# A change to a kernel

A Trainium2 kernel in Tile. Each change is traced through the code before it is run; then its result is given, and at the end why.

## The inputs

From the reference program:

~~~python
D_MODEL = 2048
BATCH = 1
SEQ = 256
DEPTH = 1
HEAD_DIM = 128
N_HEADS = D_MODEL // HEAD_DIM
N_HEADS_SB = N_HEADS // 2
N_HEADS_DIL = N_HEADS - N_HEADS_SB
D_SB = N_HEADS_SB * HEAD_DIM
D_DIL = N_HEADS_DIL * HEAD_DIM
QKV_WIDTH = 3 * (D_SB + D_DIL)
DILATED_BRANCHES = ((128, 1), (512, 4), (2048, 16))
QUERY_BLOCK = 128
D_FF = 5504
CONV_WIDTH = 3
ROPE_THETA = 10000.0
RMS_EPS = 1e-6
kernel_name = 'hybrid_stickbreaking_dilated_convffn_layer'
_drawn_inputs = setup_inputs
def setup_inputs(seed: int = 0) -> dict:
    key = jax.random.key(seed)
    ks = jax.random.split(key, 16)
    f32 = jnp.float32
    def gain(k, n):
        return 1.0 + 0.05 * jax.random.normal(k, (DEPTH, n), f32)
    return {
        'x': jax.random.normal(ks[0], (BATCH, SEQ, D_MODEL), f32),
        'pre_mix_gain': gain(ks[1], D_MODEL),
        'post_mix_gain': gain(ks[2], D_MODEL),
        'pre_ffn_gain': gain(ks[3], D_MODEL),
        'post_ffn_gain': gain(ks[4], D_MODEL),
        'w_in': jax.random.normal(ks[5], (DEPTH, D_MODEL, QKV_WIDTH), f32) * D_MODEL ** -0.5,
        'sb_out_gain': gain(ks[6], D_SB),
        'dil_out_gain': gain(ks[7], D_DIL),
        'w_out': jax.random.normal(ks[8], (DEPTH, D_SB + D_DIL, D_MODEL), f32) * (D_SB + D_DIL) ** -0.5,
        'w_up': jax.random.normal(ks[9], (DEPTH, D_MODEL, 2 * D_FF), f32) * D_MODEL ** -0.5,
        'conv_w': jax.random.normal(ks[10], (DEPTH, CONV_WIDTH, 2 * D_FF), f32) * CONV_WIDTH ** -0.5,
        'conv_b': 0.02 * jax.random.normal(ks[11], (DEPTH, 2 * D_FF), f32),
        'w_down': jax.random.normal(ks[12], (DEPTH, D_FF, D_MODEL), f32) * D_FF ** -0.5,
    }
def setup_inputs(seed=0):
    import zlib
    import numpy as np
    out = dict(_drawn_inputs(seed))
    spreads = {}
    factors = {'conv_b': 3.435}
    for name, (base, spread) in spreads.items():
        noise = np.random.default_rng([zlib.crc32(name.encode()), seed]).standard_normal(out[name].shape)
        drawn = base * np.exp(spread * noise) if base else spread * noise
        out[name] = __import__('jax').numpy.asarray(drawn.astype(out[name].dtype))
    for name, factor in factors.items():
        out[name] = (out[name] * factor).astype(out[name].dtype)
    return out
~~~

## The kernel

This version passes the check below.

~~~python
from contextlib import ExitStack
import numpy as np
import concourse.bass as bass
import concourse.tile as tile
from concourse import mybir
from concourse._compat import with_exitstack
F32 = mybir.dt.float32
F32R = mybir.dt.float32r
BF16 = mybir.dt.bfloat16
AF = mybir.ActivationFunctionType
ALU = mybir.AluOpType
PSUM = bass.MemoryType.PSUM
P = 128
D = 2048
S = 256
KT = D // P
NH = 16
DFF = 5504
FT = DFF // P
EPS = 1e-6
RAW_BUFS = 5
SCALE = 128.0 ** -0.5
NEG = -1e30
C_ID, C_TRI, C_LNC, C_COS, C_SIN, C_MSK, C_END = 0, 128, 256, 640, 896, 1152, 1280
P_PRE, P_HEAD, P_FFN, P_CW, P_CB, P_END = 0, 16, 32, 48, 48 + 258, 48 + 258 + 86
@with_exitstack
def layer_kernel(ctx: ExitStack, tc: tile.TileContext, a, out: bass.AP):
    nc = tc.nc
    V, A, T, G = nc.vector, nc.scalar, nc.tensor, nc.gpsimd
    cpool = ctx.enter_context(tc.tile_pool(name="cpool", bufs=1))
    wpool = ctx.enter_context(tc.tile_pool(name="wpool", bufs=3))
    small = ctx.enter_context(tc.tile_pool(name="small", bufs=4))
    ps_mm = ctx.enter_context(tc.tile_pool(name="ps_mm", bufs=4, space=PSUM))
    ps_at = ctx.enter_context(tc.tile_pool(name="ps_at", bufs=4, space=PSUM))
    HALF = 1024
    def load(src, w):
        raws = []
        for lo in range(0, w, HALF):
            n = min(HALF, w - lo)
            raw = wpool.tile([P, n], F32, tag="raw", name="raw", bufs=RAW_BUFS, padded_shape=[P, HALF])
            nc.sync.dma_start(raw, src[:, lo:lo + n])
            raws.append(raw)
        return raws
    def split(raws):
        parts = []
        for raw in raws:
            n = raw.shape[1]
            wh = wpool.tile([P, n], F32R, tag="wh", name="wh", bufs=4, padded_shape=[P, HALF])
            wl = wpool.tile([P, n], F32R, tag="wl", name="wl", bufs=4, padded_shape=[P, HALF])
            A.copy(wh, raw)
            V.tensor_tensor(wl, raw, wh.bitcast(F32), op=ALU.subtract)
            parts.append((wh, wl))
        return parts
    def mm_stationary(ps, parts, hi, lo):
        for i, (wh, wl) in enumerate(parts):
            for j in range(8):
                k = 8 * i + j
                ws = wh[:, j * P:(j + 1) * P]
                T.matmul(ps, ws, hi[:, k, :], start=(k == 0), stop=False)
                T.matmul(ps, ws, lo[:, k, :], start=False, stop=False)
            for j in range(8):
                k = 8 * i + j
                T.matmul(ps, wl[:, j * P:(j + 1) * P], hi[:, k, :], start=False, stop=(k == KT - 1))
    def mm_moving(ps, parts, hi, lo, k0, first, last):
        for i, (wh, wl) in enumerate(parts):
            n = wh.shape[1] // 512
            for t in range(2):
                ts = slice(t * P, (t + 1) * P)
                for j in range(n):
                    k = k0 + 2 * i + j
                    ws = wh[:, j * 512:(j + 1) * 512]
                    T.matmul(ps[t], hi[:, k, ts], ws, start=(first and i == 0 and j == 0), stop=False)
                    T.matmul(ps[t], lo[:, k, ts], ws, start=False, stop=False)
                for j in range(n):
                    k = k0 + 2 * i + j
                    T.matmul(ps[t], hi[:, k, ts], wl[:, j * 512:(j + 1) * 512], start=False,
                             stop=(last and i == len(parts) - 1 and j == n - 1))
    def rstd_of(v, n):
        l = small.tile([P, n], F32, tag=f"rl{n}", name="rl")
        A.activation(l, v, AF.Ln)
        r0 = small.tile([P, n], F32, tag=f"r0{n}", name="r0")
        A.activation(r0, l, AF.Exp, scale=-0.5)
        q = small.tile([P, n], F32, tag=f"rq{n}", name="rq")
        V.tensor_tensor(q, r0, r0, op=ALU.mult)
        V.tensor_tensor(q, q, v, op=ALU.mult)
        V.tensor_scalar(q, q, -0.5, 1.5, op0=ALU.mult, op1=ALU.add)
        r = small.tile([P, n], F32, tag=f"rr{n}", name="rr")
        V.tensor_tensor(r, r0, q, op=ALU.mult)
        return r
    chunks = []
    for g in range(4):
        for kq in range(4):
            chunks.append(("v", g, kq, a["w_v"][g, kq], 2048))
        for h in range(4 * g, 4 * g + 4):
            for s in range(2):
                chunks.append(("qk", h, s, a["w_qk"][h, s], 2048))
    for c0, c1 in ((0, 1), (2, 3)):
        for c, kqs in ((c0, (0, 1, 2)), (c1, (0, 1, 2)), (c0, (3,)), (c1, (3,))) if c0 == 0 else ((2, (0, 1, 2, 3)), (3, (0, 1, 2, 3))):
            for kq in kqs:
                chunks.append(("out", c, kq, a["w_o"][c, kq], 2048))
    for j in range(FT):
        for s in range(2):
            chunks.append(("up", j, s, a["w_up"][j, s], 2048))
    NDK = (FT + 3) // 4
    for c in range(4):
        for kq in range(NDK):
            n = min(4, FT - 4 * kq)
            chunks.append(("down", c, kq, a["w_dn"][c, :, kq * 2048:kq * 2048 + n * 512], n * 512))
    raws, parts_of = {}, {}
    LOADS, SPLITS = 2, 1
    def ahead(i):
        while len(raws) < min(len(chunks), i + 1 + LOADS):
            j = len(raws)
            raws[j] = load(chunks[j][3], chunks[j][4])
        while len(parts_of) < min(len(chunks), i + 1 + SPLITS):
            j = len(parts_of)
            parts_of[j] = split(raws[j])
        return parts_of[i]
    par = cpool.tile([P, P_END], F32, name="par")
    A.dma_start(par, a["par"])
    cst = cpool.tile([P, C_END], F32, name="cst")
    x1 = cpool.tile([P, 2, D], F32, name="x1")
    hT = [cpool.tile([P, KT, S], F32R, tag=f"hT{i}", name=f"hT{i}") for i in range(2)]
    ident = cst[:, C_ID:C_ID + P]
    phA = tc.tile_pool(name="phA", bufs=2)
    apool = phA.__enter__()
    mix = [apool.tile([P, NH, S], F32R, name=f"mix{i}", bufs=1) for i in range(2)]
    mg = apool.tile([P, 2, D], F32, name="mg", bufs=1)
    gbc = apool.tile([P, D], F32, name="gbc", bufs=1)
    raws[0] = None
    for p4 in range(4):
        xt = wpool.tile([P, 4, S], F32, tag="raw", name="xt", bufs=RAW_BUFS)
        nc.sync.dma_start(xt, a["xT"][:, p4 * 4 * S:(p4 + 1) * 4 * S].rearrange("p (k s) -> p k s", k=4))
        if p4 == 0:
            raws[0] = load(chunks[0][3], chunks[0][4])
        for j in range(4):
            k = 4 * p4 + j
            gp = par[:, P_PRE + k:P_PRE + k + 1]
            A.activation(hT[0][:, k, :], xt[:, j, :], AF.Copy, scale=gp)
            V.scalar_tensor_tensor(hT[1][:, k, :], xt[:, j, :], gp, hT[0][:, k, :].bitcast(F32), op0=ALU.mult, op1=ALU.subtract)
    A.dma_start(cst, a["cst"])
    A.dma_start(x1, a["x"].rearrange("(t p) d -> p t d", p=P))
    negones = cpool.tile([P, P], F32, name="negones")
    G.memset(negones, -1.0)
    ones = cpool.tile([P, P], F32, name="ones")
    G.memset(ones, 1.0)
    idb = cpool.tile([P, P], BF16, name="idb")
    mskb = cpool.tile([P, P], BF16, name="mskb")
    G.tensor_copy(idb, ident)
    G.tensor_copy(mskb, cst[:, C_MSK:C_MSK + P])
    ss = small.tile([P, 2], F32, tag="ssx", name="ssx", bufs=1)
    for t in range(2):
        A.activation(mg[:, t, :], x1[:, t, :], AF.Square, accum_out=ss[:, t:t + 1])
    v0 = small.tile([P, 2], F32, tag="vx", name="vx", bufs=1)
    V.tensor_scalar(v0, ss, 1.0 / D, EPS, op0=ALU.mult, op1=ALU.add)
    r0_ = rstd_of(v0, 2)
    rstd1 = cpool.tile([P, 2], F32, name="rstd1")
    V.tensor_copy(rstd1, r0_)
    def along_rows(r, name):
        ps = ps_at.tile([P, S], F32, tag="at", name=name)
        for t in range(2):
            dg = small.tile([P, P], F32, tag="diag", name="diag", bufs=1)
            V.tensor_scalar(dg, ident, r[:, t:t + 1], None, op0=ALU.mult)
            T.matmul(ps[:, t * P:(t + 1) * P], ones, dg, start=True, stop=True)
        return ps
    rB = apool.tile([P, 2, S], F32, name="rB", bufs=1)
    rps = along_rows(rstd1, "rps")
    V.tensor_scalar(rB[:, 0, :], rps, SCALE, None, op0=ALU.mult)
    V.tensor_copy(rB[:, 1, :], rps)
    cosR = apool.tile([P, 2, S], F32, name="cosR", bufs=1)
    sinR = apool.tile([P, 2, S], F32, name="sinR", bufs=1)
    for s in range(2):
        V.tensor_tensor(cosR[:, s, :], cst[:, C_COS:C_COS + S], rB[:, s, :], op=ALU.mult)
        V.tensor_tensor(sinR[:, s, :], cst[:, C_SIN:C_SIN + S], rB[:, s, :], op=ALU.mult)
    vts = {}
    def finish_head(h, at, den):
        vt = vts[h // 4]
        hc = slice((h % 4) * P, (h % 4 + 1) * P)
        po = ps_at.tile([P, 2, P], F32, tag="at", name="po")
        T.matmul(po[:, 0, :], at[:, 0:P], vt[:, 0, hc], start=True, stop=True)
        T.matmul(po[:, 1, :], at[:, P:2 * P], vt[:, 0, hc], start=True, stop=False)
        T.matmul(po[:, 1, :], at[:, 2 * P:3 * P], vt[:, 1, hc], start=False, stop=True)
        hs = small.tile([P, 2], F32, tag="hs", name="hs")
        for t in range(2):
            jk = apool.tile([P, P], F32, tag="jk", name="jk")
            A.activation(jk, po[:, t, :], AF.Square, accum_out=hs[:, t:t + 1])
        v = small.tile([P, 2], F32, tag="hv", name="hv")
        if den is None:
            V.tensor_scalar(v, hs, 1.0 / P, EPS, op0=ALU.mult, op1=ALU.add)
        else:
            e2 = small.tile([P, 2], F32, tag="e2", name="e2")
            V.scalar_tensor_tensor(e2, den, EPS, den, op0=ALU.mult, op1=ALU.mult)
            V.scalar_tensor_tensor(v, hs, 1.0 / P, e2, op0=ALU.mult, op1=ALU.add)
        r = rstd_of(v, 2)
        on = apool.tile([P, 2, P], F32, tag="on", name="on")
        for t in range(2):
            V.tensor_scalar(on[:, t, :], po[:, t, :], r[:, t:t + 1], None, op0=ALU.mult)
        yield
        pt = ps_at.tile([P, S], F32, tag="at", name="pt")
        for t in range(2):
            T.transpose(pt[:, t * P:(t + 1) * P], on[:, t, :], ident)
        gp = par[:, P_HEAD + h:P_HEAD + h + 1]
        A.activation(mix[0][:, h, :], pt, AF.Copy, scale=gp)
        V.scalar_tensor_tensor(mix[1][:, h, :], pt, gp, mix[0][:, h, :].bitcast(F32), op0=ALU.mult, op1=ALU.subtract)
    def stick_head(h, ps):
        qk = apool.tile([P, 2, S], F32, tag="qk", name="qk", bufs=3)
        V.tensor_tensor(qk, ps, rB, op=ALU.mult)
        yield
        z = ps_at.tile([P, 3 * P], F32, tag="at", name="z")
        T.matmul(z[:, 0:S], qk[:, 1, 0:P], qk[:, 0, :], start=True, stop=False, skip_group_check=True)
        T.matmul(z[:, S:3 * P], qk[:, 1, P:S], qk[:, 0, P:S], start=False, stop=False, skip_group_check=True)
        T.matmul(z[:, 0:P], idb, mskb, start=False, stop=False, skip_group_check=True)
        T.matmul(z[:, S:3 * P], idb, mskb, start=False, stop=True, skip_group_check=True)
        e = apool.tile([P, 3 * P], F32, tag="t15", name="e", bufs=3)
        A.activation(e, z, AF.Abs)
        A.activation(e, e, AF.Exp, scale=-1.0)
        A.activation(e, e, AF.Ln, bias=1.0)
        sp = apool.tile([P, 3 * P], F32, tag="t15", name="sp", bufs=3)
        V.scalar_tensor_tensor(sp, z, 0.0, e, op0=ALU.max, op1=ALU.add)
        yield
        T.matmul(z, cst[:, C_TRI:C_TRI + P], sp, start=False, stop=False, skip_group_check=True)
        T.matmul(z[:, P:S], negones, sp[:, S:3 * P], start=False, stop=True, skip_group_check=True)
        at = apool.tile([P, 3 * P], F32, tag="atw", name="atw", bufs=3)
        A.activation(at, z, AF.Exp)
        yield
        yield from finish_head(h, at, None)
    def dilated_head(h, ps):
        rot = apool.tile([P, 2, S], F32, tag="t2", name="rot", bufs=3)
        A.copy(rot[0:64], ps[64:128])
        A.copy(rot[64:128], ps[0:64])
        qk = apool.tile([P, 2, S], F32, tag="qk", name="qk", bufs=3)
        V.tensor_tensor(qk, ps, cosR, op=ALU.mult)
        V.tensor_tensor(rot, rot, sinR, op=ALU.mult)
        V.tensor_tensor(qk, qk, rot, op=ALU.add)
        yield
        z = ps_at.tile([P, 3 * P], F32, tag="at", name="z")
        T.matmul(z[:, 0:P], qk[:, 0, 0:P], qk[:, 1, 0:P], start=True, stop=True)
        T.matmul(z[:, P:3 * P], qk[:, 0, P:S], qk[:, 1, :], start=True, stop=True)
        sm = apool.tile([P, 3 * P], F32, tag="t15", name="sm", bufs=3)
        m = small.tile([P, 2], F32, tag="m", name="m")
        den = small.tile([P, 2], F32, tag="den", name="den")
        for t, cs in ((0, slice(0, P)), (1, slice(P, 3 * P))):
            V.tensor_tensor_reduce(sm[:, cs], z[:, cs], cst[:, C_LNC + cs.start:C_LNC + cs.stop], scale=1.0, scalar=NEG,
                                   op0=ALU.add, op1=ALU.max, accum_out=m[:, t:t + 1])
        V.tensor_scalar(m, m, -1.0, None, op0=ALU.mult)
        for t, cs in ((0, slice(0, P)), (1, slice(P, 3 * P))):
            A.activation(sm[:, cs], sm[:, cs], AF.Exp, bias=m[:, t:t + 1], accum_out=den[:, t:t + 1])
        yield
        pt = ps_at.tile([P, 3 * P], F32, tag="at", name="ptw")
        for i in range(3):
            T.transpose(pt[:, i * P:(i + 1) * P], sm[:, i * P:(i + 1) * P], ident)
        at = apool.tile([P, 3 * P], F32, tag="atw", name="atw", bufs=3)
        A.copy(at, pt)
        yield
        yield from finish_head(h, at, den)
    class Rows:
        def __init__(self, dst, name):
            self.dst = dst
            self.ss = small.tile([P, 2, 4], F32, tag="ss" + name, name="ss" + name, bufs=1)
        def take(self, ps, t, c):
            cs = slice(c * 512, (c + 1) * 512)
            V.tensor_tensor(self.dst[:, t, cs], ps, gbc[:, cs], op=ALU.mult)
            jk = wpool.tile([P, 512], BF16, tag="jks", name="jks", bufs=1)
            A.activation(jk, ps, AF.Square, accum_out=self.ss[:, t, c:c + 1])
        def rstd(self):
            v = small.tile([P, 2], F32, tag="rv", name="rv")
            for t in range(2):
                jk = small.tile([P, 4], F32, tag="rj", name="rj")
                V.tensor_scalar(jk, self.ss[:, t, :], 1.0 / D, EPS, op0=ALU.mult, op1=ALU.add, accum_out=v[:, t:t + 1])
            return rstd_of(v, 2)
    active = []
    def step():
        for gen in list(active):
            if next(gen, "end") == "end":
                active.remove(gen)
    mm = {}
    rows = None
    up_u = {}
    r2B = None
    yt = None
    phB = None
    conv = None
    for i, (kind, p, s, _, w) in enumerate(chunks):
        parts = ahead(i)
        if kind == "v":
            if s == 0:
                mm["v"] = [ps_mm.tile([P, 512], F32, tag="mm", name="mmv") for _ in range(2)]
            mm_moving(mm["v"], parts, hT[0], hT[1], 4 * s, s == 0, s == 3)
            if s == 3:
                vts[p] = apool.tile([P, 2, 512], F32, tag="vt", name="vt")
                for t in range(2):
                    A.activation(vts[p][:, t, :], mm["v"][t], AF.Copy, scale=rstd1[:, t:t + 1])
        elif kind == "qk":
            if s == 0:
                mm["qk"] = ps_mm.tile([P, 2, S], F32, tag="mm", name="mmqk")
            mm_stationary(mm["qk"][:, s, :], parts, hT[0], hT[1])
            if s == 1:
                active.append(stick_head(p, mm["qk"]) if p < 8 else dilated_head(p, mm["qk"]))
        elif kind == "out":
            if s == 0:
                mm["out", p] = [ps_mm.tile([P, 512], F32, tag="mm", name="mmo") for _ in range(2)]
                if rows is None:
                    nc.sync.dma_start(gbc, a["gpost"][0:1, :].partition_broadcast(P))
                    rows = Rows(mg, "o")
            mm_moving(mm["out", p], parts, mix[0], mix[1], 4 * s, s == 0, s == 3)
            if s == 3:
                for t in range(2):
                    rows.take(mm["out", p][t], t, p)
            if p == 3 and s == 3:
                r = rows.rstd()
                for c in range(4):
                    cs = slice(c * 512, (c + 1) * 512)
                    for t in range(2):
                        V.scalar_tensor_tensor(x1[:, t, cs], mg[:, t, cs], r[:, t:t + 1], x1[:, t, cs], op0=ALU.mult, op1=ALU.add)
                    for b in range(2):
                        pt = ps_at.tile([P, 2, S], F32, tag="at", name="pth")
                        for j in range(2):
                            k = 4 * c + 2 * b + j
                            for t in range(2):
                                T.transpose(pt[:, j, t * P:(t + 1) * P], x1[:, t, k * P:(k + 1) * P], ident)
                        for j in range(2):
                            k = 4 * c + 2 * b + j
                            gp = par[:, P_FFN + k:P_FFN + k + 1]
                            A.activation(hT[0][:, k, :], pt[:, j, :], AF.Copy, scale=gp)
                            V.scalar_tensor_tensor(hT[1][:, k, :], pt[:, j, :], gp, hT[0][:, k, :].bitcast(F32),
                                                   op0=ALU.mult, op1=ALU.subtract)
                ss2 = small.tile([P, 2], F32, tag="ssx", name="ss2", bufs=1)
                for t in range(2):
                    A.activation(mg[:, t, :], x1[:, t, :], AF.Square, accum_out=ss2[:, t:t + 1])
                v2 = small.tile([P, 2], F32, tag="vx", name="v2", bufs=1)
                V.tensor_scalar(v2, ss2, 1.0 / D, EPS, op0=ALU.mult, op1=ALU.add)
                r2 = rstd_of(v2, 2)
                r2B = cpool.tile([P, S], F32, name="r2B")
                V.tensor_copy(r2B, along_rows(r2, "r2ps"))
                phA.__exit__(None, None, None)
                phB = ctx.enter_context(tc.tile_pool(name="phB", bufs=2))
                yt = [phB.tile([P, FT, S], F32R, name=f"yt{i}", bufs=1) for i in range(2)]
        elif kind == "up":
            ps = ps_mm.tile([P, S], F32, tag="mm", name="mmu")
            mm_stationary(ps, parts, hT[0], hT[1])
            f = FT * s + p
            cw = lambda n: par[:, P_CW + 3 * f + n:P_CW + 3 * f + n + 1]
            u = phB.tile([P, S], F32, tag="u", name="u")
            V.tensor_tensor(u, ps, r2B, op=ALU.mult)
            cv = phB.tile([P, S], F32, tag=f"cv{s}", name="cv")
            A.activation(cv, u, AF.Identity, scale=cw(2), bias=par[:, P_CB + f:P_CB + f + 1])
            V.scalar_tensor_tensor(cv[:, 1:], u[:, :S - 1], cw(1), cv[:, 1:], op0=ALU.mult, op1=ALU.add)
            V.scalar_tensor_tensor(cv[:, 2:], u[:, :S - 2], cw(0), cv[:, 2:], op0=ALU.mult, op1=ALU.add)
            if s == 0:
                A.activation(cv, cv, AF.Gelu_apprx_tanh)
                conv = cv
            else:
                V.tensor_tensor(cv, conv, cv, op=ALU.mult)
                A.copy(yt[0][:, p, :], cv)
                V.tensor_tensor(yt[1][:, p, :], cv, yt[0][:, p, :].bitcast(F32), op=ALU.subtract)
        else:
            if s == 0:
                mm["dn"] = [ps_mm.tile([P, 512], F32, tag="mm", name="mmd") for _ in range(2)]
                if p == 0:
                    gbc = cpool.tile([P, D], F32, tag="hT1", name="gbc2", padded_shape=[P, KT * S])
                    nc.sync.dma_start(gbc, a["gpost"][1:2, :].partition_broadcast(P))
                    fg = cpool.tile([P, 2, D], F32, tag="hT0", name="fg")
                    rows = Rows(fg, "d")
            mm_moving(mm["dn"], parts, yt[0], yt[1], 4 * s, s == 0, s == NDK - 1)
            if s == NDK - 1:
                for t in range(2):
                    rows.take(mm["dn"][t], t, p)
                if p == 3:
                    r = rows.rstd()
                    for c in range(4):
                        cs = slice(c * 512, (c + 1) * 512)
                        for t in range(2):
                            V.scalar_tensor_tensor(fg[:, t, cs], fg[:, t, cs], r[:, t:t + 1], x1[:, t, cs], op0=ALU.mult, op1=ALU.add)
                            nc.sync.dma_start(out[t * P:(t + 1) * P, cs], fg[:, t, cs])
        step()
def _constants():
    f32 = np.float32
    c = np.zeros((P, C_END), f32)
    i = np.arange(P)
    c[:, C_ID:C_ID + P] = np.eye(P, dtype=f32)
    c[:, C_TRI:C_TRI + P] = np.where(i[:, None] >= i[None, :], f32(-1), f32(0))
    q, k = np.arange(S)[:, None], np.arange(S)[None, :]
    d = q - k
    n = np.zeros((S, S), np.int64)
    for window, dil in ((128, 1), (512, 4), (2048, 16)):
        n += (d >= 0) & (d % dil == 0) & (d // dil <= window // dil)
    ln = np.where(n > 0, np.log(np.maximum(n, 1)), NEG).astype(f32)
    c[:, C_LNC:C_LNC + P] = ln[:P, :P]
    c[:, C_LNC + P:C_LNC + 3 * P] = ln[P:, :]
    inv = f32(10000.0) ** (-np.arange(0, P, 2, dtype=f32) / f32(P))
    ang = np.arange(S, dtype=f32)[None, :] * inv[:, None].astype(f32)
    c[:, C_COS:C_COS + S] = np.concatenate([np.cos(ang), np.cos(ang)], 0)
    c[:, C_SIN:C_SIN + S] = np.concatenate([-np.sin(ang), np.sin(ang)], 0)
    c[:, C_MSK:C_MSK + P] = np.where(i[:, None] >= i[None, :], f32(NEG), f32(0))
    return c
def _laid_out(inp):
    x = np.asarray(inp["x"])[0]
    w_in = np.asarray(inp["w_in"])[0]
    blk = w_in.reshape(KT, P, 48, P).transpose(2, 1, 0, 3)
    q = np.concatenate([blk[0:8], blk[24:32]], 0)
    k = np.concatenate([blk[8:16], blk[32:40]], 0)
    wv = w_in.reshape(4, 4, P, 12, 512).transpose(3, 0, 2, 1, 4)
    cols = lambda v, n: np.asarray(v).reshape(n, P).T
    heads = np.concatenate([np.asarray(inp["sb_out_gain"])[0], np.asarray(inp["dil_out_gain"])[0]])
    par = np.concatenate([
        cols(inp["pre_mix_gain"], KT), cols(heads, NH), cols(inp["pre_ffn_gain"], KT),
        np.asarray(inp["conv_w"])[0].reshape(3, 2 * FT, P).transpose(2, 1, 0).reshape(P, 6 * FT),
        cols(inp["conv_b"], 2 * FT)], 1)
    arrays = {
        "x": x,
        "xT": x.T.reshape(KT, P, S).transpose(1, 0, 2).reshape(P, KT * S),
        "w_qk": np.stack([q, k], 1).reshape(NH, 2, P, 2048),
        "w_v": np.concatenate([wv[4:6], wv[10:12]], 0).reshape(4, 4, P, 2048),
        "w_o": np.asarray(inp["w_out"])[0].reshape(4, 4, P, 4, 512).transpose(3, 0, 2, 1, 4).reshape(4, 4, P, 2048),
        "w_up": np.asarray(inp["w_up"])[0].reshape(KT, P, 2, FT, P).transpose(3, 2, 1, 0, 4).reshape(FT, 2, P, 2048),
        "w_dn": np.asarray(inp["w_down"])[0].reshape(FT, P, 4, 512).transpose(2, 1, 0, 3).reshape(4, P, FT * 512),
        "par": par,
        "gpost": np.concatenate([np.asarray(inp["post_mix_gain"]), np.asarray(inp["post_ffn_gain"])], 0),
        "cst": _constants(),
    }
    return {n: np.ascontiguousarray(v) for n, v in arrays.items()}
def kernel(**inputs):
    import concourse.bacc as bacc
    from concourse.bass_utils import run_bass_kernel_spmd
    nc = bacc.Bacc("TRN2", target_bir_lowering=False, num_devices=1)
    arrays = _laid_out(inputs)
    aps = {n: nc.dram_tensor(f"in_{n}", v.shape, F32, kind="ExternalInput").ap() for n, v in arrays.items()}
    out = nc.dram_tensor("out_0", (S, D), F32, kind="ExternalOutput").ap()
    with tile.TileContext(nc) as tc:
        layer_kernel(tc, aps, out)
    r = run_bass_kernel_spmd(nc, [{f"in_{n}": v for n, v in arrays.items()}], core_ids=[0])
    return np.asarray(r.results[0]["out_0"]).reshape(1, S, D)
~~~

## The check

Each version is built for the chip and then run in the instruction-level simulator with its race detector on. The run must end, and the outputs must be finite and agree with the reference within bounds. A version can fail by a data race, a semaphore race, a deadlock, NaN or inf, wrong values, a read of memory that it has not written, or a refusal by the build. The simulator fills memory that was never written with NaN and refuses most reads of bytes that still belong to an earlier tile. Tile gives a tile its slot at its first write; tiles of one tag take their slots in the order in which the code first writes them, while other ready work may be reordered; a deadlock over slots is found when the kernel is built.

## Change 1, to the kernel above

~~~diff
--- before.py
+++ after.py
@@ -33,10 +33,10 @@
     ps_mm = ctx.enter_context(tc.tile_pool(name="ps_mm", bufs=4, space=PSUM))
     ps_at = ctx.enter_context(tc.tile_pool(name="ps_at", bufs=4, space=PSUM))
     HALF = 1024
-    def load(src, w):
+    def load(src, w, piece=HALF):
         raws = []
-        for lo in range(0, w, HALF):
-            n = min(HALF, w - lo)
+        for lo in range(0, w, piece):
+            n = min(piece, w - lo)
             raw = wpool.tile([P, n], F32, tag="raw", name="raw", bufs=RAW_BUFS, padded_shape=[P, HALF])
             nc.sync.dma_start(raw, src[:, lo:lo + n])
             raws.append(raw)
@@ -62,19 +62,21 @@
                 k = 8 * i + j
                 T.matmul(ps, wl[:, j * P:(j + 1) * P], hi[:, k, :], start=False, stop=(k == KT - 1))
     def mm_moving(ps, parts, hi, lo, k0, first, last):
+        k1 = k0
         for i, (wh, wl) in enumerate(parts):
             n = wh.shape[1] // 512
             for t in range(2):
                 ts = slice(t * P, (t + 1) * P)
                 for j in range(n):
-                    k = k0 + 2 * i + j
+                    k = k1 + j
                     ws = wh[:, j * 512:(j + 1) * 512]
                     T.matmul(ps[t], hi[:, k, ts], ws, start=(first and i == 0 and j == 0), stop=False)
                     T.matmul(ps[t], lo[:, k, ts], ws, start=False, stop=False)
                 for j in range(n):
-                    k = k0 + 2 * i + j
+                    k = k1 + j
                     T.matmul(ps[t], hi[:, k, ts], wl[:, j * 512:(j + 1) * 512], start=False,
                              stop=(last and i == len(parts) - 1 and j == n - 1))
+            k1 += n
     def rstd_of(v, n):
         l = small.tile([P, n], F32, tag=f"rl{n}", name="rl")
         A.activation(l, v, AF.Ln)
@@ -106,18 +108,21 @@
         for kq in range(NDK):
             n = min(4, FT - 4 * kq)
             chunks.append(("down", c, kq, a["w_dn"][c, :, kq * 2048:kq * 2048 + n * 512], n * 512))
-    raws, parts_of = {}, {}
+    raws, parts_of, between = {}, {}, {}
     LOADS, SPLITS = 2, 1
     def ahead(i):
         while len(raws) < min(len(chunks), i + 1 + LOADS):
             j = len(raws)
+            if j in between:
+                nc.sync.dma_start(*between[j])
             raws[j] = load(chunks[j][3], chunks[j][4])
         while len(parts_of) < min(len(chunks), i + 1 + SPLITS):
             j = len(parts_of)
             parts_of[j] = split(raws[j])
         return parts_of[i]
+    A.preload_act_table_set("natural_log_exp_and_others")
+    gpre = cpool.tile([P, KT], F32, name="gpre")
     par = cpool.tile([P, P_END], F32, name="par")
-    A.dma_start(par, a["par"])
     cst = cpool.tile([P, C_END], F32, name="cst")
     x1 = cpool.tile([P, 2, D], F32, name="x1")
     hT = [cpool.tile([P, KT, S], F32R, tag=f"hT{i}", name=f"hT{i}") for i in range(2)]
@@ -127,35 +132,42 @@
     mix = [apool.tile([P, NH, S], F32R, name=f"mix{i}", bufs=1) for i in range(2)]
     mg = apool.tile([P, 2, D], F32, name="mg", bufs=1)
     gbc = apool.tile([P, D], F32, name="gbc", bufs=1)
-    raws[0] = None
-    for p4 in range(4):
-        xt = wpool.tile([P, 4, S], F32, tag="raw", name="xt", bufs=RAW_BUFS)
-        nc.sync.dma_start(xt, a["xT"][:, p4 * 4 * S:(p4 + 1) * 4 * S].rearrange("p (k s) -> p k s", k=4))
-        if p4 == 0:
-            raws[0] = load(chunks[0][3], chunks[0][4])
-        for j in range(4):
-            k = 4 * p4 + j
-            gp = par[:, P_PRE + k:P_PRE + k + 1]
-            A.activation(hT[0][:, k, :], xt[:, j, :], AF.Copy, scale=gp)
-            V.scalar_tensor_tensor(hT[1][:, k, :], xt[:, j, :], gp, hT[0][:, k, :].bitcast(F32), op0=ALU.mult, op1=ALU.subtract)
-    A.dma_start(cst, a["cst"])
-    A.dma_start(x1, a["x"].rearrange("(t p) d -> p t d", p=P))
+    xt = mg.rearrange("p t d -> p (t d)").rearrange("p (k s) -> p k s", k=KT)
+    def load_x(lo, hi):
+        nc.sync.dma_start(xt[:, lo:hi, :], a["xT"][:, lo * S:hi * S].rearrange("p (k s) -> p k s", k=hi - lo))
+    def split_x(lo, hi):
+        for k in range(lo, hi):
+            gp = gpre[:, k:k + 1]
+            A.activation(hT[0][:, k, :], xt[:, k, :], AF.Copy, scale=gp)
+            V.scalar_tensor_tensor(hT[1][:, k, :], xt[:, k, :], gp, hT[0][:, k, :].bitcast(F32), op0=ALU.mult, op1=ALU.subtract)
+    raws[0], parts_of[0] = [], []
+    for k in range(4):
+        raws[0] += load(chunks[0][3][:, k * 512:(k + 1) * 512], 512)
+        load_x(k, k + 1)
+        if k == 0:
+            nc.sync.dma_start(gpre, a["par"][:, P_PRE:P_PRE + KT])
+        split_x(k, k + 1)
+        parts_of[0] += split(raws[0][k:k + 1])
+    for i in range(1, 4):
+        load_x(4 * i, 4 * i + 4)
+        raws[i] = load(chunks[i][3], chunks[i][4])
+        split_x(4 * i, 4 * i + 4)
+        if i == 1:
+            parts_of[1] = split(raws[1])
+    between[4] = (x1[:, 0, :], a["x"][0:P, :])
+    between[5] = (x1[:, 1, :], a["x"][P:S, :])
+    between[6] = (cst, a["cst"])
+    between[7] = (par, a["par"])
     negones = cpool.tile([P, P], F32, name="negones")
     G.memset(negones, -1.0)
     ones = cpool.tile([P, P], F32, name="ones")
     G.memset(ones, 1.0)
     idb = cpool.tile([P, P], BF16, name="idb")
     mskb = cpool.tile([P, P], BF16, name="mskb")
-    G.tensor_copy(idb, ident)
-    G.tensor_copy(mskb, cst[:, C_MSK:C_MSK + P])
-    ss = small.tile([P, 2], F32, tag="ssx", name="ssx", bufs=1)
-    for t in range(2):
-        A.activation(mg[:, t, :], x1[:, t, :], AF.Square, accum_out=ss[:, t:t + 1])
-    v0 = small.tile([P, 2], F32, tag="vx", name="vx", bufs=1)
-    V.tensor_scalar(v0, ss, 1.0 / D, EPS, op0=ALU.mult, op1=ALU.add)
-    r0_ = rstd_of(v0, 2)
+    rB = apool.tile([P, 2, S], F32, name="rB", bufs=1)
+    cosR = apool.tile([P, 2, S], F32, name="cosR", bufs=1)
+    sinR = apool.tile([P, 2, S], F32, name="sinR", bufs=1)
     rstd1 = cpool.tile([P, 2], F32, name="rstd1")
-    V.tensor_copy(rstd1, r0_)
     def along_rows(r, name):
         ps = ps_at.tile([P, S], F32, tag="at", name=name)
         for t in range(2):
@@ -163,15 +175,21 @@
             V.tensor_scalar(dg, ident, r[:, t:t + 1], None, op0=ALU.mult)
             T.matmul(ps[:, t * P:(t + 1) * P], ones, dg, start=True, stop=True)
         return ps
-    rB = apool.tile([P, 2, S], F32, name="rB", bufs=1)
-    rps = along_rows(rstd1, "rps")
-    V.tensor_scalar(rB[:, 0, :], rps, SCALE, None, op0=ALU.mult)
-    V.tensor_copy(rB[:, 1, :], rps)
-    cosR = apool.tile([P, 2, S], F32, name="cosR", bufs=1)
-    sinR = apool.tile([P, 2, S], F32, name="sinR", bufs=1)
-    for s in range(2):
-        V.tensor_tensor(cosR[:, s, :], cst[:, C_COS:C_COS + S], rB[:, s, :], op=ALU.mult)
-        V.tensor_tensor(sinR[:, s, :], cst[:, C_SIN:C_SIN + S], rB[:, s, :], op=ALU.mult)
+    def first_norm():
+        G.tensor_copy(idb, ident)
+        G.tensor_copy(mskb, cst[:, C_MSK:C_MSK + P])
+        ss = small.tile([P, 2], F32, tag="ssx", name="ssx", bufs=1)
+        for t in range(2):
+            A.activation(gbc, x1[:, t, :], AF.Square, accum_out=ss[:, t:t + 1])
+        v0 = small.tile([P, 2], F32, tag="vx", name="vx", bufs=1)
+        V.tensor_scalar(v0, ss, 1.0 / D, EPS, op0=ALU.mult, op1=ALU.add)
+        V.tensor_copy(rstd1, rstd_of(v0, 2))
+        rps = along_rows(rstd1, "rps")
+        V.tensor_scalar(rB[:, 0, :], rps, SCALE, None, op0=ALU.mult)
+        V.tensor_copy(rB[:, 1, :], rps)
+        for s in range(2):
+            V.tensor_tensor(cosR[:, s, :], cst[:, C_COS:C_COS + S], rB[:, s, :], op=ALU.mult)
+            V.tensor_tensor(sinR[:, s, :], cst[:, C_SIN:C_SIN + S], rB[:, s, :], op=ALU.mult)
     vts = {}
     def finish_head(h, at, den):
         vt = vts[h // 4]
@@ -280,6 +298,8 @@
     yt = None
     phB = None
     conv = None
+    late = None
+    LATE = 2
     for i, (kind, p, s, _, w) in enumerate(chunks):
         parts = ahead(i)
         if kind == "v":
@@ -287,9 +307,20 @@
                 mm["v"] = [ps_mm.tile([P, 512], F32, tag="mm", name="mmv") for _ in range(2)]
             mm_moving(mm["v"], parts, hT[0], hT[1], 4 * s, s == 0, s == 3)
             if s == 3:
-                vts[p] = apool.tile([P, 2, 512], F32, tag="vt", name="vt")
+                late = LATE if p == 0 else 0
+        if kind in ("v", "qk") and late is not None:
+            if late == 0:
+                g = p // 4 if kind == "qk" else p
+                if g == 0:
+                    first_norm()
+                vts[g] = apool.tile([P, 2, 512], F32, tag="vt", name="vt")
                 for t in range(2):
-                    A.activation(vts[p][:, t, :], mm["v"][t], AF.Copy, scale=rstd1[:, t:t + 1])
+                    A.activation(vts[g][:, t, :], mm["v"][t], AF.Copy, scale=rstd1[:, t:t + 1])
+                late = None
+            else:
+                late -= 1
+        if kind == "v":
+            pass
         elif kind == "qk":
             if s == 0:
                 mm["qk"] = ps_mm.tile([P, 2, S], F32, tag="mm", name="mmqk")
~~~

### Trace

1. Hunks in order.
- `load` gains `piece`, default HALF.
- `mm_moving` carries `k1`, advanced by `n`.
- `between` adds DMAs in `ahead`. The diff also adds a table preload and a `gpre` tile, and drops the early `par` DMA.
- The start-up uses `xt` as a view of `mg`, four 512-wide pieces of chunk 0 in tags raw/wh/wl, then chunks 1 to 3.
- x1, cst and par are loaded at chunks 4 to 7.
- `rB`, `cosR` and `sinR` are declared earlier, and `first_norm` holds the old norm with `gbc` as scratch.
- `late` delays the V evacuation from PSUM tag mm.

2. Do the indices in `mm_moving` hold? For chunk 0 there are four parts with `n = 512 // 512 = 1`, so k is 0, 1, 2, 3. An ordinary chunk with s=2 has parts of n=2, so k is 8, 9, then 10, 11. The last down chunk is 1536 wide with parts of 1024 and 512, so k is 40, 41, 42, equal to the old formula. `start` is true once per `ps[t]`, at i=0, j=0 of s=0. `stop` falls at the last part of s=3 in the v and out groups, and of s=10 in the down groups. The sums are those of before.

3. Chunk 0 is loaded as `chunks[0][3][:, k*512:(k+1)*512]` with w=512, so the loop over `piece` gives one raw each. `raws[0][k:k+1]` is a one-element list. The part k covers weight rows of k-tile k, which matches `hT[:, k]`.

4. Does `xt` cover x? `mg` has 2*2048 = 4096 elements and `k s` is 16*256 = 4096. `load_x` writes k = 0, 1, 2, 3, then 4-8, 8-12, 12-16, each before its `split_x`. The view shares `mg`, so the later `V.tensor_tensor(self.dst[:, t, cs], ...)` in the out phase is ordered after the `split_x` reads by Tile's tracking. The first reader of the scale is `gp = gpre[:, k:k + 1]`, and the DMA into `gpre` from par columns 0 to 16 comes at k == 0 before `split_x(0, 1)`.

5. Slots of `wh`, bufs=4. Chunk 0 now takes all four, and `parts_of[1] = split(raws[1])` stands before chunk 0's matmuls in the code. Can this lock? wh5 needs the slot of wh1, released by part 0's matmuls for t=0 and t=1. Those read wh1, wl1, `hT[..][:, 0]` and write two mm banks, all earlier than wh5 and none waiting on it. Slots are taken at first write and ready work on TensorE may go ahead, so the matmuls are emitted first. wh6 likewise waits on part 1. wh7 and wh8 (chunk 2, split in `ahead(1)`) take the slots of wh3 and wh4. There is no cycle; ScalarE and VectorE stall only until chunk 0's matmuls end.

6. Slots of `raw`, bufs=5. Raws 1 to 4 are chunk 0, 5 and 6 chunk 1, 7 and 8 chunk 2, 9 and 10 chunk 3. Raw 6 reuses raw 1, freed by its split. Raw 10 reuses raw 5, freed after wh5 and wl5, which step 5 shows progress. The x loads no longer use this tag. The `load_x(12, 16)` DMA stands before raws 9 and 10, so no hT column waits on raw 10. Later on, chunks i+1 and i+2 hold four raws, under five.

7. When do the `between` DMAs appear? `raws` has 4 keys at the start. `ahead(2)` brings j=4 (x1 row half 0), `ahead(3)` j=5 (half 1), `ahead(4)` j=6 (cst), `ahead(5)` j=7 (par). Shapes: `x1[:, 0, :]` is [128, 2048], the same as `a["x"][0:P, :]`.

8. Trip of `late`: at i=3 it is set to 2 and falls to 1; at i=4 it falls to 0; at i=5 `late == 0`, kind qk, p=0, g=0. `ahead(5)` has already run, so x1 and cst are written in code before `first_norm` reads them. `first_norm` writes rstd1, rB, cosR, sinR, idb and mskb. `vts[0]` follows, then `stick_head(0)` is appended, and its first step reads rB in the same trip. The first read of mskb is at i=6. The first `finish_head` read of `vts[0]` is at i=8, and its read of par at i=9. Every writer precedes its reader. For p=1, `late = 0` at s==3 evacuates at once with g=p, as before, up to p=3.

9. PSUM: the two V banks now stay held through i=5, and head 0's qk bank is taken at i=4, so three of four mm slots are in use. Head 1 takes another at i=6. `mm["v"]` is rebound only at i=12, so the delayed read still names group 0. `along_rows` takes one "at" slot while no head is active. Its matmuls wait for statistics whose x1 DMA writes a cpool tile of its own and needs no raw slot. This closes without a cycle.

10. The Square output into `gbc` is [P, 2048] against `x1[:, t, :]` of [P, 2048]. The later gpost DMA into `gbc` is a tracked WAW, long after. GpSimd copies read SBUF only.

11. Space in bytes per partition.
- cpool: 1568+5120+16384+32768+512+512+256+256+1024 = 58400, plus rstd1 32 and gpre 64, is 58496.
- wpool: 20480+32768+1024 = 54272.
- phA: 32768+16384+8192+6144+1024+2048+6144+4608+4608+6144+8192 = 96256.
- small, with 32-byte padding: about 2050.

The total is near 211074 against about 208 KiB usable (the Trainium skill's SBUF page). phB is 88064+2048+4096 = 94208, less than phA. The 64 added bytes fit.

12. `A.preload_act_table_set("natural_log_exp_and_others")`: the ScalarE page of the Trainium skill names that set and says the compiler's own pass places a load before activations that need one, so values do not depend on the preload. Whether the builder method accepts this call is not in the printed lines, and a residue of doubt stays. `mg.rearrange` on a tile is the other new form; the old code only rearranged DRAM operands.

13. Weighing: no missing writer, slot cycle, bank reuse or index slip was found. The riskiest new access is wh5 before chunk 0's matmuls, closed by those matmuls depending on nothing at or after `split(raws[1])`. The forecast is a pass, with a small chance of a refusal over the new calls.

Verdict before the run: it passes the check (chance of passing: 86 in 100).

### Result

The version passed the check.

## Why change 1 passed

A near version read memory that it had not written, or went out of bounds:

~~~text
RuntimeError: Attempt to read data for sbuf tensor rB_174 (id: 42) accessed memory that's uninitialized
~~~

From that version to this one:

~~~diff
--- before.py
+++ after.py
@@ -300,5 +300,5 @@
     conv = None
     late = None
-    LATE = 3
+    LATE = 2
     for i, (kind, p, s, _, w) in enumerate(chunks):
         parts = ahead(i)
~~~

The weakest place is the delayed start of the norm. Head 0 reads `rB` in its first step, `V.tensor_tensor(qk, ps, rB, op=ALU.mult)`, and that step runs at i=5: `stick_head` is appended there and `step()` closes the same trip. Only `first_norm` writes `rB`.

`LATE = 2` keeps this right. At i=3 `late` becomes 2 and the block just below takes it to 1, at i=4 it reaches 0, and at i=5 `late == 0` calls `first_norm()`. That block stands before the qk branch and `step()`, so the write comes first in the code and Tile orders the read after it. The x1 and cst DMAs have also been issued by then, in `ahead(2)` to `ahead(4)`.

With `LATE = 3` the counter reads 2, 1, 0 after i=3, 4, 5, so `first_norm` comes at i=6, one trip after head 0's read. The message names `rB_174` as uninitialized, and `LATE` is the only line that differs. The deciding rule comes from the code and the message: Tile orders a read only after writes that precede it in the code, so a writer placed later gives the read no data.

On a chip. No chip run of this version is shown, and a pass in the simulator leaves that open.

The trace in hindsight. The forecast was right. Step 8 decided it: it counted `late` through i=3, 4 and 5 and placed `first_norm` before head 0's read of `rB` in that same trip. Recounted: `ahead(5)` brings j=7, mskb is first read at i=6, `vts[0]` at i=8, par by `finish_head` at i=9, and cpool, wpool and phA come to 58496, 54272 and 96256 bytes. Step 13 named wh5 as the riskiest access; the near version shows that `LATE = 2` had no trip to spare either. The pass settles the doubt of step 12: the build accepts `preload_act_table_set` and `mg.rearrange`. Step 12 was the one resting on lines not printed.

To carry over. When a change delays a block that writes shared tiles by a trip counter, run the counter by hand, count the decrement in the trip that sets it, and compare the firing trip with the first generator step that reads those tiles.
